# A change to a kernel

A Trainium2 kernel in raw Bass. Each change is traced through the code before it is run; then its result is given, and at the end why.

## The inputs

From the reference program:

~~~python
D_MODEL = 1024
BATCH = 1
SEQ = 1024
DEPTH = 2
DEC_BATCH = 8
DEC_SEQ = 8
PAST_LEN = 1024
PAGE_SIZE = 128
HEAD_DIM = 64
N_EVEN = (DEPTH + 1) // 2
N_ODD = DEPTH // 2
NSA_HEADS = 8
NSA_KV = 2
NSA_REP = NSA_HEADS // NSA_KV
CMP_STRIDE = 16
CMP_BLOCK = 2 * CMP_STRIDE
CMP_HIDDEN = 2 * HEAD_DIM
SEL_BLOCK = 64
N_SELECT = 16
WINDOW = 512
Q_BLOCK = 128
ROPE_DIM = HEAD_DIM // 4
ROPE_THETA = 500000.0
RWKV_HEADS = 8
RWKV_WIDTH = RWKV_HEADS * HEAD_DIM
LORA_W = 64
LORA_A = 64
LORA_G = 128
RWKV_GN_EPS = 64e-5
GLA_HEADS = 4
GLA_DK = D_MODEL // 2 // GLA_HEADS
GLA_DV = D_MODEL // GLA_HEADS
GLA_RANK = 16
GLA_TAU = 16.0
GLA_CHUNK = 64
D_FF = ((8 * D_MODEL // 3 + 255) // 256) * 256
NSA_Q = NSA_HEADS * HEAD_DIM
NSA_KVW = 3 * 2 * NSA_KV * HEAD_DIM
NSA_IN = NSA_Q + NSA_KVW + 3 * NSA_HEADS
RWKV_IN = 3 * RWKV_WIDTH + LORA_W + LORA_A + LORA_G
EVEN_IN = NSA_IN + RWKV_IN
MIX_WIDTH = NSA_Q + RWKV_WIDTH
GLA_KW = GLA_HEADS * GLA_DK
GLA_VW = GLA_HEADS * GLA_DV
~~~

The reference program's inputs, by name, type and shape:

~~~text
x_prompt: float32 [1, 1024, 1024]
x_sample: float32 [8, 8, 1024]
cache_nsa_kv: float32 [1, 80, 128, 4, 2, 64]
cache_nsa_win: float32 [1, 8, 512, 2, 2, 64]
state_rwkv: float32 [1, 8, 8, 64, 64]
state_rwkv_shift: float32 [1, 8, 1792]
state_gla: float32 [1, 8, 4, 128, 256]
page_table: int32 [8, 8]
norm_mix: float32 [2, 1024]
norm_ffn: float32 [2, 1024]
w_in_even: float32 [1, 1024, 3096]
nsa_qnorm: float32 [1, 64]
nsa_knorm: float32 [1, 3, 64]
cmp_w1: float32 [1, 2, 32, 64, 128]
cmp_w2: float32 [1, 2, 128, 64]
cmp_pe: float32 [1, 2, 32, 64]
rwkv_mu: float32 [1, 1792]
rwkv_w0: float32 [1, 512]
rwkv_wB: float32 [1, 64, 512]
rwkv_a0: float32 [1, 512]
rwkv_aB: float32 [1, 64, 512]
rwkv_gB: float32 [1, 128, 512]
rwkv_kk: float32 [1, 512]
rwkv_ka: float32 [1, 512]
rwkv_rk: float32 [1, 8, 64]
rwkv_ln_w: float32 [1, 512]
rwkv_ln_b: float32 [1, 512]
w_out_even: float32 [1, 1024, 1024]
w_in_odd: float32 [1, 1024, 3088]
gla_gate_up: float32 [1, 16, 512]
gla_gate_b: float32 [1, 512]
gla_norm: float32 [1, 256]
w_out_odd: float32 [1, 1024, 1024]
ffn_gate: float32 [2, 1024, 2816]
ffn_up: float32 [2, 1024, 2816]
ffn_down: float32 [2, 2816, 1024]
~~~

## The kernel

This version passes the check below. Parts that the changes do not touch are left out, as marked.

~~~python
from contextlib import ExitStack
import numpy as np
import concourse.bass as bass
from concourse import mybir
F32 = mybir.dt.float32
F32R = mybir.dt.float32r
I32 = mybir.dt.int32
BF16 = mybir.dt.bfloat16
ALU = mybir.AluOpType
ACT = mybir.ActivationFunctionType
AX = mybir.AxisListType.X
ds = bass.ds
P = 128
D = 1024
KT = D // P
# ... lines 16 to 81 left out
    def next(self, engine, n=1):
# ... lines 83 to 85 left out
class Signal(Counted):
    def __init__(self, nc, ctx, name):
        Counted.__init__(self, ctx.enter_context(nc.semaphore(name)))
def signals(nc, ctx, prefix, listed):
    return names(**{n: Signal(nc, ctx, prefix + n) for n in listed.split()})
def allocate(nc, ctx):
# ... lines 92 to 100 left out
    low = ctx.enter_context(nc.sbuf_tensor("resid_low", [P, KT, TOK], F32R))
    g = names(nc=nc, param=param, col=col, resid=resid, resid_low=low, mean=sb("mean", [P, P]))
# ... lines 103 to 111 left out
def allocate_mixer(g, ctx, shapes):
# ... lines 113 to 124 left out
    if layer == 0:
        ctx.enter_context(g.nc.sbuf_tensor("act_place", [P, KT, TOK], F32))
# ... lines 127 to 154 left out
FF_SEMS = "early high both " \
# ... lines 156 to 166 left out
def output_and_feed_forward(g, layer, act_in, waiting, held, w_out, gain, w_gate, w_up, w_down, hid, const_size, resid_from, resid_to, win_to, win_from):
# ... lines 168 to 170 left out
    with ExitStack() as ctx:
        def at(n, offset, shape, dt=F32):
            with ExitStack() as own:
                if offset:
                    own.enter_context(nc.sbuf_tensor(f"{name}{n}_before", [P, offset], F32))
                return own.enter_context(nc.sbuf_tensor(name + n, shape, dt))
# ... lines 177 to 214 left out
        early, high, both = (Counted(x) for x in (fs.early, fs.high, fs.both))
# ... lines 216 to 338 left out
        def _(pool):
            def low_out(i):
                pool.wait_ge(hi, i + 1)
                k = 2 if i == 0 else 0
                if k:
                    early.mark(pool.tensor_tensor(wl[0][:, 0:k, :], loaded(0)[:, 0:k, :], wh[0][:, 0:k, :].bitcast(F32), ALU.subtract))
                pool.tensor_tensor(wl[i % 2][:, k:KT, :], loaded(i)[:, k:KT, :], wh[i % 2][:, k:KT, :].bitcast(F32), ALU.subtract).then_inc(lo, 1)
# ... lines 346 to 435 left out
        def _(act):
# ... lines 437 to 506 left out
            for k in range(begun):
                if layer == 1:
                    act.wait_ge(g.acts_here[k], 16)
                high.mark(act.activation(ah[k][:, :], act_in[:, k, :], ACT.Copy))
            high_out(0)
            for k in range(begun, KT):
# ... lines 513 to 516 left out
                high.mark(act.activation(ah[k][:, :], act_in[:, k, :], ACT.Copy))
# ... lines 518 to 613 left out
        def _(dve):
            def subtract(to, x, y):
                return dve.tensor_tensor(to, x, y, ALU.subtract)
# ... lines 617 to 629 left out
            def set_difference(j):
                subtract(block_sum(j, 4), half(j, 1), half(j, 0))
            def set_sums(j):
# ... lines 633 to 636 left out
                dve.scalar_tensor_tensor(a(3), a(4), own, a(6), ALU.mult, ALU.subtract)
                dve.drain()
                dve.scalar_tensor_tensor(a(2), half(j + 4, 0), other, a(3), ALU.mult, ALU.add).then_inc(sums_ready, 1)
            def third_sum(j):
                dve.scalar_tensor_tensor(block_sum(j, 5), half(j, 1), gain[:, j:j + 1], block_sum(j, 6), ALU.mult, ALU.subtract)\
                   .then_inc(sums_ready, 1)
            def opening(j, s):
                dve.wait_ge(set_high[s], j + 1)
                to, high = set_of(j, 1, s), set_of(j, 0, s).bitcast(F32)
                if s in (0, 1, 4):
                    t = j + 4 * (s == 1)
                    x = block_sum(j, 4) if s == 4 else half(t, 0)
                    m = dve.scalar_tensor_tensor(to, x, gain[:, t:t + 1], high, ALU.mult, ALU.subtract)
                else:
                    m = subtract(to, block_sum(j, s), high)
                m.then_inc(set_low[s], 1)
            def next_set(p, s):
                for x, (a, z) in enumerate(zone_parts(p)):
                    dve.wait_ge(set_high[s], 4 + 2 * p + x + 1)
                    m = subtract(part(sets, a, z, 1, s), part(sets_raw, a, z, 1, s), part(sets, a, z, 0, s).bitcast(F32))
                m.then_inc(set_low[s], 1)
            def quarter_sums(n):
# ... lines 659 to 664 left out
                subtract(to[2], a21, a11)
                dve.drain()
                subtract(to[0], a11, to[1])
                dve.drain()
                dve.tensor_tensor(to[3], a12, to[0], ALU.add).then_inc(summed, 1)
            def low_quarters(n, f):
# ... lines 671 to 673 left out
                subtract(ql[f][:, 0:k, :], x, qh[f][:, 0:k, :].bitcast(F32)).then_inc(quarter_low[f], 1)
            def low_sum(n, i):
                k = len(zones(n))
                dve.wait_ge(sum_high, 4 * n + i + 1)
                subtract(sl[:, i, 0:k, :], sum_of(n, i), sh[:, i, 0:k, :].bitcast(F32)).then_inc(sum_low, 1)
# ... lines 679 to 703 left out
            def turn(i):
# ... lines 705 to 709 left out
                subtract(turned[:, 2, :], quarter(ups, 1), quarter(ups, 0))
                subtract(turned[:, 3, :], quarter(ups, 1), quarter(ups, 3))
                dve.drain()
                subtract(turned[:, 1, :], turned[:, 2, :], quarter(ups, 3))
# ... lines 714 to 718 left out
            for k in range(KT):
                high.next(dve)
                if layer == 1 and k == 5:
                    dve.wait_ge(lo, 2)
                both.mark(subtract(al[k][:, :], act_in[:, k, :], ah[k][:, :].bitcast(F32)))
# ... lines 724 to 857 left out
def nsa_project(g, d, rw, c):
# ... lines 859 to 865 left out
    with ExitStack() as ctx:
# ... lines 867 to 983 left out
        def _(dve):
# ... lines 985 to 1006 left out
            for t, R in tiles:
# ... lines 1008 to 1033 left out
                dve.tensor_tensor(v[:, :, 0:8], rot[0:R, 0], rot[0:R, 1], ALU.subtract)
# ... lines 1035 to 1727 left out
def rwkv_mix(g, d, late):
    nc = g.nc
    with ExitStack() as ctx:
# ... lines 1731 to 1740 left out
        b = names(
# ... lines 1742 to 1757 left out
            low=sb("low", [P, 4, 64]), lowi=sb("lowi", [P, 4, 64]),
# ... lines 1759 to 1773 left out
def rwkv_mixed(dve, g, b, i, x, out):
# ... lines 1775 to 1777 left out
    dve.tensor_tensor(o8[:, :, 1:8], x8[:, :, 0:7], x8[:, :, 1:8], ALU.subtract)
    dve.tensor_tensor(o8[:, :, 0:1], b.shift[:, i, :].unsqueeze(2), x8[:, :, 0:1], ALU.subtract)
# ... lines 1780 to 1782 left out
def rwkv_features(g, d, b, s, w_here, small, st_here, sq, rs):
# ... lines 1784 to 1791 left out
    with nc.Block() as block:
# ... lines 1793 to 1899 left out
        def _(dve):
            ar = lambda which: b.ar[0][:, :, which, :]
            chunked = lambda x: x.rearrange("p (c t) -> p c t", t=64)
            def mixed(x):
# ... lines 1904 to 1907 left out
                dve.tensor_tensor(out[:, 1:NP], y[:, 0:NP - 1], y[:, 1:NP], ALU.subtract)
# ... lines 1909 to 1941 left out
            s.decay_read.mark(dve.tensor_tensor(b.e[:, :], b.cum[:, :], b.lw_[:, :], ALU.subtract))
            s.a_ready.next(dve)
            dve.tensor_scalar(scratch, b.a[:, :], 1.0, col("ka"), ALU.subtract, ALU.mult)
# ... lines 1945 to 1965 left out
def rwkv_heads(g, d, b, s, w_here, st_here, stored, y_stored, filled, taken):
# ... lines 1967 to 2011 left out
    with nc.Block() as block:
# ... lines 2013 to 2033 left out
        def _(pool):
            for j in range(1, 4):
# ... lines 2036 to 2040 left out
                spared.mark(pool.tensor_scalar(b.spare[j % 2], b.a[:, :], 1.0, g.col["ka"][:, j:j + 1], ALU.subtract, ALU.mult))
        @block.tensor
        def _(pe):
# ... lines 2044 to 2067 left out
            def inverse(j, i, level):
# ... lines 2069 to 2081 left out
                for q in range(0, n if level < 6 else 0, 2):
# ... lines 2083 to 2088 left out
                    if level < last:
                        for c, f, to in tiles:
                            pe.matmul(g.ps[to, c % 2, at:at + 64], b.low[f, c, :], up_[f, c, 0, :], start=True, stop=True)
                    for c, f, to in tiles:
                        mm = pe.matmul(g.ps[to, c % 2, at + 64:at + P], b.lowi[f, c, :], up_[f, c, 1, :] if level else g.id2[f, :], start=True, stop=True)
                    if level < last:
                        for c, f, to in tiles:
                            mm = pe.matmul(g.ps[to, 5 + c % 2, at // 2:at // 2 + 64], up_[f, c, 0, :], b.low[f, c, :], start=True, stop=True)
# ... lines 2097 to 2329 left out
        def _(act):
# ... lines 2331 to 2428 left out
            def lower(i, level):
# ... lines 2430 to 2434 left out
                if level < last:
                    s.lowered.mark(act.activation(by_parity(b.low, n), lower_of(n), ACT.Copy))
# ... lines 2437 to 2457 left out
        def _(dve):
            def masks(j, i):
# ... lines 2460 to 2466 left out
                dve.tensor_tensor(b.low[:, 0:n, :], g.ps[:, 6, 0:64 * n].rearrange("p (c t) -> p c t", t=64), over(below), ALU.mult)
                dve.drain()
                dve.tensor_tensor(b.lowi[:, 0:n, :], b.low[:, 0:n, :], over(g.id2), ALU.add)
# ... lines 2470 to 2472 left out
            def inverse(j, i, level):
# ... lines 2474 to 2478 left out
                if level < 6:
                    s.powers.next(dve)
                    if level < last:
                        dve.tensor_copy(by_parity(up_[:, :, :, :].rearrange("p c x t -> p c (x t)"), n), upper_of(n))
                        s.lowered.next(dve)
                        m = dve.tensor_tensor(b.lowi[:, 0:n, :], b.low[:, 0:n, :], g.id2.unsqueeze(1).to_broadcast([P, n, 64]), ALU.add)
# ... lines 2485 to 2519 left out
            def mix(j, what, step):
# ... lines 2521 to 2523 left out
                if step == 0:
                    for c in range(3):
                        consumed(dve, j, f"{what}{c}")
                    dve.tensor_tensor(out[:, 1:NP], x[:, 0:NP - 1], x[:, 1:NP], ALU.subtract)
# ... lines 2528 to 2536 left out
            def beside(j, x):
# ... lines 2538 to 2569 left out
                if j == 0:
# ... lines 2571 to 2573 left out
                    if x == 8:
                        dve.drain()
                        summed.mark(dve.tensor_tensor(b.lw_[:, :], b.cum[:, :], b.lw_[:, :], ALU.subtract))
# ... lines 2577 to 2619 left out
                if j < 2:
# ... lines 2621 to 2623 left out
                    if x == 35:
                        dve.drain()
                        summed.mark(dve.tensor_tensor(b.lw_[:, :], b.cum[:, :], b.lw_[:, :], ALU.subtract))
# ... lines 2627 to 2654 left out
GLA_SLOTS = 3
def gla_units():
    return ["G"] + [x + str(n) for n in range(4) for x in (("K", "Q", "A", "B") if n == 0 else ("K", "Q", "A", "B", "R", "S"))] + ["R", "S"]
def gla_mix(g, d, const_size):
    nc = g.nc
    with ExitStack() as ctx:
# ... lines 2661 to 2664 left out
        with ExitStack() as first:
            first.enter_context(nc.sbuf_tensor("gl_norm_before", [P, const_size - here_size + 2 * TOK + 16], F32))
# ... lines 2667 to 2672 left out
        b = names(
            stage=two("stage", [P, KT, P]), high=sb("high", [P, GLA_SLOTS, KT, P], F32R), low=sb("low", [P, GLA_SLOTS, KT, P], F32R),
# ... lines 2675 to 2682 left out
        s = names(filled=sem("filled"), taken_a=sem("taken_a"), taken_d=sem("taken_d"), cleared=sem("cleared"), high_done=sem("high_done"), low_done=sem("low_done"))
# ... lines 2684 to 2687 left out
    return b.stage
def gla_heads(g, d, b, s, signal, here, first_here, small, st_here, st_stored, st8_stored, o_stored, rs):
# ... lines 2690 to 2694 left out
    first = "G0 K0 Q0 G1 L0 K1 G2 L1 L2 K2 Q1 Q2 V0 V1 V2 V3 V4 V5 V6 V7 V8 F0 F1 F2 F3 F4 F5 F6 F7 F8"
    middle = ("S0 L0 L1 L2 S1 K0 K1 N0 N1 S2 K2 N2 N3 N4 Q0 S3 Q1 Q2 S4 V0 V1 S5 V2 V3 S6 V4 V5 S7 V6 S8 V7 S9 V8 R0 "
              "R1 F0 F1 R2 F2 F3 R3 F4 F5 R4 F6 F7 F8 R5")
# ... lines 2698 to 2720 left out
        if n >= 4:
            consumed(eng, *order[n - 4])
    def outer_bank(h, t):
        return 2 if h == 3 and t == 9 else 0
    def gate_of(h, y):
        return (b.q, b.k)[y][:, :] if h == 3 else b.gate[:, y, :]
    rows = lambda t: P if t < 8 else NS
    units = gla_units()
    unit = {}
    for h in phases:
        n = h + 1
        if h < 0:
            unit[h, "G"] = units.index("G")
        if n < 4:
            for kind, name in (("K", "K"), ("Q", "Q"), ("V", "A")):
                unit[h, kind] = units.index(f"{name}{n}")
        if 0 <= h < 4:
            unit[h, "R"] = units.index(f"R{h + 1}") if h < 3 else len(units) - 2
    def weights(u):
        name, to = units[u], b.stage[u % 2]
        n = int(name[1]) if len(name) > 1 else 4
        if name == "G":
            return to[:, :, 64:80], d.w_gla_gd
        if name[0] in "QK":
            return to[:, :, :], d.w_gla_qk[n + 4 * (name[0] == "K")]
        if name[0] in "AB":
            o = P * (name[0] == "B")
            return to[:, :, :], d.w_gla_v[n, :, :, o:o + P]
        return to[:, :, :], d.w_gla_r[2 * (n - 1) + (name[0] == "S")]
    def used(eng, u):
        name = units[u]
        n = int(name[1]) if len(name) > 1 else 4
        if name == "G":
            full(eng, -1, "G2")
        elif name[0] in "KQ":
            full(eng, n - 1, name[0] + "2")
        elif name[0] in "AB":
            full(eng, n - 1, "V8")
        else:
            full(eng, n - 1, "R2" if name[0] == "R" else "R5")
    def next_units(h, x):
        first_of = 6 * h + 5
        listed = {(-1, "G2"): [3], (-1, "K2"): [4], (-1, "Q2"): [5], (-1, "V8"): [6, 7]}
        if h >= 0 and h < 3:
            listed |= {(h, "K2"): [first_of + 3], (h, "Q2"): [first_of + 4], (h, "V8"): [first_of + 5, first_of + 6],
                       (h, "R2"): [first_of + 7], (h, "R5"): [first_of + 8] if h < 2 else []}
        return [u for u in listed.get((h, x), []) if u < len(units)]
    with nc.Block() as block:
        @block.sync
        def _(sp):
            sp.wait_ge(s.cleared, 1)
            for u in range(2):
                sp.dma_start(*weights(u)).then_inc(first_here[u], 16)
            sp.dma_start(b.up[64:80, :], d.gate_up).then_inc(small, 16)
            sp.dma_start(g.const[:, :], d.const[:, 0:g.const.shape[1]]).then_inc(g.const_here, 16)
            sp.dma_start(b.st8[:, :, :], d.sgla[0]).then_inc(st_here, 16)
            for h in phases:
                q = h - 1
                if 0 <= q < 3:
                    consumed(sp, h, "N4")
                    sp.dma_start(d.gla_out[:, 2 * q:2 * q + 2, :], b.gate[:, :, :]).then_inc(o_stored, 16)
                if h == 3:
                    full(sp, 3, "R5")
                    sp.wait_ge(s.low_done, len(units))
                    for t in range(2):
                        sp.dma_start(b.stage[t][:, :, :], d.w_out_odd[OUT_ORDER[t]]).then_inc(g.out_here[t], 16)
                    for k in range(6):
                        if k % 2 == 0:
                            sp.wait_ge(o_stored, 16 * (k // 2 + 1))
                        sp.dma_start(g.act[:, k, :], d.gla_out[:, k, :]).then_inc(g.acts_here[k], 16)
                if 0 <= h < 4:
                    state.next(sp, 16)
                    sp.dma_start(d.gl_p[h], b.st[:, h, :]).then_inc(st_stored, 16)
                    state.next(sp, 2)
                    sp.dma_start(d.gl_s[h], b.st8[:, :, :]).then_inc(st8_stored, 16)
                if 0 <= h < 3:
                    sp.wait_ge(st8_stored, 16 * (h + 1))
                    sp.dma_start(b.st8[:, :, :], d.sgla[h + 1]).then_inc(st_here, 16)
            sp.wait_ge(st_stored, 64)
            sp.wait_ge(st8_stored, 64)
# ... lines 2801 to 2819 stand in the diff
                for x in sequence(h):
                    if x == "F8":
                        pool.wait_ge(keys.sem, n + 1)
                        if n:
                            pool.wait_ge(o_ready.sem, 9 * n)
                        qe8_ready.mark(pool.tensor_tensor(b.qe8[:, :, :], b.qe[n % 2][:, NP:TOK].unsqueeze(1).to_broadcast([P, NB, NS]), g.bcol, ALU.mult))
                        consumed(pool, h, "F8")
                        if n:
                            pool.wait_ge(outer.sem, 10 * n)
# ... lines 2829 to 2835 stand in the diff
                mm.then_inc(s.filled, 1)
            xh, xl = g.act_high, g.resid_low
            split = lambda u: (b.high[:, u % GLA_SLOTS, :, :], b.low[:, u % GLA_SLOTS, :, :])
            def dense(h, x, u, c, out, opening=False):
                o, n = CH[c]
                wh, wl = split(u)
                free(pe, h, x)
                pe.wait_ge(s.low_done, u + 1)
                for k in range(KT):
                    if opening:
                        norm.normed.next(pe)
                    for i, (w, act) in enumerate(((wh, xh), (wl, xh), (wh, xl))):
                        mm = pe.matmul(out[:, 0:n], w[:, k, :], act[:, k, o:o + n], start=(k == 0 and i == 0), stop=(k == KT - 1 and i == 2))
                done(mm)
            def values(h, x, t, out):
                u = unit[h, "V"]
                i = u % GLA_SLOTS
                wh, wl = b.high[:, i:i + 2, :, :], b.low[:, i:i + 2, :, :]
                tok = slice(t * P, t * P + P) if t < 8 else slice(TOK - P, TOK)
                free(pe, h, x)
                pe.wait_ge(s.low_done, u + 2)
                for k in range(KT):
                    for j, (act, w) in enumerate(((xh, wh), (xh, wl), (xl, wh))):
                        mm = pe.matmul(out[:, 0:256].rearrange("p (a n) -> p a n", a=2), act[:, k, tok], w[:, :, k, :],
                                       start=(k == 0 and j == 0), stop=(k == KT - 1 and j == 2))
                done(mm)
            def products_out(h, t):
                v, at, qe = b.v, b.at, b.qe[h % 2]
                out = g.ps[:, 2 + (9 * h + t) % 2, 0:256]
                if 9 * h + t >= 2:
                    o_out.next(pe)
                if t < 8:
                    two = [slice(64 * c, 64 * c + 64) for c in range(2)]
                    for hr in two:
                        pe.matmul(out[hr, :], at[hr, t, :], v[hr, t, :], start=True, stop=False)
                    for c, hr in enumerate(two):
                        mm = pe.matmul(out[hr, :], qe[:, t * P + 64 * c:t * P + 64 * c + 64], b.st[:, (2 * t + c + h) % 4, :], start=False, stop=True)
                else:
                    pe.matmul(out[0:NS, :], at[0:NS, 8, :], v[0:NS, 8, :], start=True, stop=False)
                    pe.wait_ge(st_here, 16 * (h + 1))
                    qe8_ready.next(pe)
                    for r in range(NB):
                        mm = pe.matmul(out[0:NS, :], b.qe8[:, r, :], b.st8[:, r, :], start=False, stop=(r == NB - 1))
                o_ready.mark(mm)
            def step(h, t):
                if t == 0:
                    consumed(pe, h - 1, "F8")
                    consumed(pe, h - 1, "V8")
                if t < 8:
                    if t >= 1:
                        state.next(pe, 2)
                    elif h >= 1:
                        state.next(pe)
                    for c in range(2):
                        hr = slice(64 * c, 64 * c + 64)
                        mm = pe.matmul(g.ps[:, c, 0:256], b.kt[hr, t, :], b.v[hr, t, :], start=True, stop=True)
                    outer.mark(mm)
                    if t >= 1:
                        products_out(h, t - 1)
                if t == 8:
                    state.next(pe, 2)
                    products_out(h, 7)
                    products_out(h, 8)
                    kt8_ready.next(pe)
                if t == 9 and h < 3:
                    state.next(pe)
                if t == 9 and h == 3:
                    o_out.next(pe, 2)
                if t >= 8:
                    for r in range(4 * (t - 8), 4 * (t - 8) + 4):
                        mm = pe.matmul(g.ps[:, outer_bank(h, t) + r % 4 // 2, 256 * (r % 2):256 * (r % 2) + 256], b.kt8[:, r, :], b.v[0:NS, 8, :], start=True, stop=True)
                    outer.mark(mm)
            norm.next_squared.next(pe, KT)
            norm.next_summed.next(pe, KT - 2)
            for c, (o, n) in enumerate(CH):
                pe.matmul(g.ps[:, c, 0:n], g.mean[:, :], g.next_sum[:, o:o + n], start=True, stop=False)
                pe.matmul(g.ps[:, c, 0:n], g.mean[:, :], g.next_square[:, o:o + n], start=False, stop=True).then_inc(norm.mean_ready.sem, 1)
            spare_products(pe, g.ps[:, 7, 0:256], g.mean[:, :], g.next_sum[:, 0:256], 10)
            for h in phases:
                n, q = h + 1, h - 1
# ... lines 2916 to 2960 left out
        def _(act):
# ... lines 2962 to 2979 left out
            def high(u):
                act.wait_ge(*((first_here[u], 16) if u < 2 else (here[u % 2], 16 * (u // 2))))
                if u >= GLA_SLOTS:
                    used(act, u - GLA_SLOTS)
                    act.wait_ge(s.low_done, u - GLA_SLOTS + 1)
                act.activation(b.high[:, u % GLA_SLOTS, :, :], b.stage[u % 2][:, :, :], ACT.Copy).then_inc(s.high_done, 1)
# ... lines 2986 to 2991 left out
            high(0)
            rounded(0, early)
            high(1)
            rounded(0, late)
            high(2)
# ... lines 2997 to 2999 left out
            for h in phases:
                n, q = h + 1, h - 1
                for x in sequence(h):
# ... lines 3003 to 3052 left out
                    for u in next_units(h, x):
                        high(u)
        @block.vector
        def _(dve):
            def took(m):
                m.then_inc(s.taken_d, 1)
            def step(h, t):
                dec = b.dec[h % 2]
                if t == 8:
                    o_ready.next(dve, 2)
                    dve.tensor_tensor(b.st8[:, :, :], b.st8[:, :, :], dec[:, 16:24].unsqueeze(2).to_broadcast([P, NB, 256]), ALU.mult)
                    if h == 3:
                        scale(3)
                    dve.drain()
                outer.next(dve)
                if t < 8:
                    for c in range(2):
                        n = 2 * t + c
                        if c == 1 and t >= 1:
                            o_ready.next(dve)
                        if c == 0 and t == 1 and h >= 1:
                            dve.wait_ge(st_stored, 16 * h)
                        dve.drain()
                        state.mark(dve.scalar_tensor_tensor(b.st[:, (n + 1 + h) % 4, :], b.st[:, (n + h) % 4, :], dec[:, n:n + 1],
                                                            g.ps[:, c, 0:256], ALU.mult, ALU.add))
                if t >= 8:
                    y = b.st8[:, 4 * (t - 8):4 * (t - 8) + 4, :].rearrange("p (a q) t -> p a (q t)", q=2)
                    c = outer_bank(h, t)
                    state.mark(dve.tensor_tensor(y, y, g.ps[:, c:c + 2, :], ALU.add))
            def scale(q):
                raw = b.raw[q % 2]
                rooted.next(dve)
                dve.reciprocal(b.root[:, 0:8], b.root[:, 0:8])
                dve.reciprocal(b.root[0:NS, 8:9], b.root[0:NS, 8:9])
                dve.drain()
                for y in range(2):
                    part = raw[:, 4 * y:4 * y + 4, :]
                    scaled.mark(dve.tensor_tensor(part, part, b.root[:, 4 * y:4 * y + 4].unsqueeze(2).to_broadcast([P, 4, 256]), ALU.mult))
                scaled.mark(dve.tensor_scalar(raw[0:NS, 8, :], raw[0:NS, 8, :], b.root[0:NS, 8:9], None, ALU.mult))
            def gated(h, t):
                q = h - 1
                ps = bank(h, f"N{t}")
                if t == 0:
                    consumed(dve, q, "R5")
                full(dve, h, f"N{t}")
                to = b.gate if q < 3 else g.act[:, 6:8, :]
                if t < 4:
                    y, tok = t // 2, slice(512 * (t % 2), 512 * (t % 2) + 512)
                    m = dve.scalar_tensor_tensor(to[:, y, tok], ps, g.col["gn"][:, y:y + 1], gate_of(q, y)[:, tok], ALU.mult, ALU.mult)
                else:
                    for y in range(2):
                        m = dve.scalar_tensor_tensor(to[:, y, NP:TOK], ps[:, NS * y:NS * y + NS], g.col["gn"][:, y:y + 1], gate_of(q, y)[:, NP:TOK],
                                                     ALU.mult, ALU.mult)
                took(m)
            def logs(n):
                dve.drain()
                dve.tensor_scalar(b.kd[:, :], b.cum[:, :], 0.0, None, ALU.min)
                soft.next(dve)
                dve.drain()
                dve.tensor_tensor(b.kd[:, :], b.kd[:, :], b.e[:, :], ALU.subtract)
                dve.drain()
                dve.tensor_scalar(b.kd[:, :], b.kd[:, :], 1.0 / 16.0, None, ALU.mult)
                dve.drain()
                dve.tensor_tensor_scan(b.cum[:, :], g.scan, b.kd[:, :], 0.0, ALU.mult, ALU.add)
                dve.drain()
                cp, cs = b.cum[:, 0:NP].rearrange("p (c t) -> p c t", t=64), b.cum[:, NP:TOK].rearrange("p (c t) -> p c t", t=8)
                for i, (a, z) in enumerate(((31, 3), (63, 7))):
                    dve.tensor_copy(b.ref[:, i, 0:16].unsqueeze(2), cp[:, :, a:a + 1])
                    dve.tensor_copy(b.ref[:, i, 16:24].unsqueeze(2), cs[:, :, z:z + 1])
            def shifts():
                dve.drain()
                for i, sign, to in ((0, 1, b.qs), (0, -1, b.ks), (1, -1, b.kd)):
                    for lo, hi, size in ((0, NP, 64), (NP, TOK, 8)):
                        x = b.cum[:, lo:hi].rearrange("p (c t) -> p c t", t=size)
                        y = to[:, lo:hi].rearrange("p (c t) -> p c t", t=size)
                        r = b.ref[:, i, 0:16] if lo == 0 else b.ref[:, i, 16:24]
                        r = r.unsqueeze(2).to_broadcast([P, (hi - lo) // size, size])
                        m = dve.tensor_tensor(y, x, r, ALU.subtract) if sign > 0 else dve.tensor_tensor(y, r, x, ALU.subtract)
                shifted.mark(m)
            def weighted(h, n):
                exped.next(dve)
                consumed(dve, h, "Q2")
# ... lines 3135 to 3140 stand in the diff
                dve.drain()
# ... lines 3142 to 3147 stand in the diff
                    if k >= 1:
# ... lines 3149 to 3154 stand in the diff
                n, q = h + 1, h - 1
                for x in sequence(h):
                    kind, t = x[0], int(x[1])
                    if kind == "S":
                        step(h, t)
                    if x == "S0" and q >= 0:
                        scale(q)
                    if kind == "N":
                        gated(h, t)
                    if kind == "L":
                        o, m = CH[t]
                        full(dve, h, x)
# ... lines 3167 to 3172 stand in the diff
                    if x == "V1":
                        weighted(h, n)
                    if x == "S9" and 0 <= h < 3:
                        dve.memset(b.st[:, (h + 1) % 4, :], 0.0)
                    if kind == "F":
                        R = rows(t)
                        full(dve, h, x)
                        if t == 0 and n >= 1:
                            dve.wait_ge(o_ready.sem, 9 * n)
                        dve.tensor_tensor(b.at[0:R, t, :], bank(h, x)[0:R, 0:64], (g.upto if t < 8 else g.upto8)[0:R, :], ALU.mult)
                        took(dve.tensor_copy(b.kt[0:R, t, :], bank(h, x)[0:R, P:2 * P]))
def program(nc, d, shapes):
    const_size = sum(int(np.prod(v[1:])) for v in shapes.values())
    with ExitStack() as ctx:
        g = allocate(nc, ctx)
        g.spilled = nc.dram_tensor("spilled_tokens", (P, KT, TOK), F32, kind="Internal").ap()
        g.parked = nc.dram_tensor("parked_tokens", (P, KT, TOK), F32, kind="Internal").ap()
        hid = nc.dram_tensor("hidden_sets", (PAIRS, 7, P, HALF), F32, kind="Internal").ap()
        load_inputs(g, d)
        for layer in range(2):
            g.layer = layer
            with ExitStack() as mixer:
                m = allocate_mixer(g, mixer, shapes if layer == 0 else {n: shapes[n] for n in GLA_CONST})
                m.norms = 2 * layer
                held = None
                if layer == 0:
                    with ExitStack() as nsa:
                        with ExitStack() as late:
                            rw = rwkv_mix(m, d, late)
                            nsa_layer_buffers(m, nsa)
                            c = compress_buffers(m, nsa)
                            nsa_project(m, d, rw, c)
                        nsa_compress(m, d, c)
                        sample_buffers(m, nsa)
                        nsa_prompt(m, d)
                        nsa_sample(m, d)
                else:
                    m.ff_ids = g.ff_ids
                    held = gla_mix(m, d, const_size)
            if layer == 0:
                used = set(nc.free_semaphores)
                g.ff_sems = feed_forward_signals(nc, ctx)
                g.ff_ids = sorted(used - set(nc.free_semaphores))
            g.norms = 2 * layer + 1
            output_and_feed_forward(g, layer, m.act, d.rwkv_out, held, (d.w_out_even, d.w_out_odd)[layer],
                                    g.col["ffn"][:, KT * layer:KT * layer + KT], d.wg[layer], d.wu[layer], d.wd[layer], hid, const_size, (d.x, g.spilled)[layer], (g.spilled, d.y)[layer], d.win_rows, d.cache_win_rows)
        finish_stores(g)
def finish_stores(g):
    with g.nc.Block() as block:
        @block.sync
        def _(sp):
            sp.wait_ge(g.window_copied, NB * 16)
            sp.wait_ge(g.resid_stored, 2 * KT * 16)
def pack(inp):
    inp = {k: np.asarray(v) for k, v in inp.items()}
    out = {}
    def weight(w, n):
        a, b = w.shape
        return np.ascontiguousarray(w.reshape(a // P, P, b // n, n).transpose(2, 1, 0, 3))
    def column(v):
        return v.reshape(-1, P).T
    x = np.concatenate([inp["x_prompt"].reshape(NP, D), inp["x_sample"].reshape(NS, D)])
    out["x"] = np.ascontiguousarray(x.T.reshape(KT, P, TOK).transpose(1, 0, 2))
    out["const"] = np.concatenate([v.reshape(P, -1) for v in _constants().values()], axis=1)
    w = inp["w_in_even"][0]
    q = w[:, 0:512].reshape(D, 2, 4, HD).transpose(0, 2, 1, 3).reshape(D, 512)
    kv = w[:, 512:1280].reshape(D, 3, 2, P)
    nsa = np.concatenate([q, kv[:, :, 0].reshape(D, 384), kv[:, :, 1].reshape(D, 384), w[:, 1280:1304]], axis=1)
    out["w_nsa"] = np.ascontiguousarray(nsa.reshape(KT, P, NSAW).transpose(1, 0, 2))
    order = np.concatenate([np.arange(1536, 1792)] + [np.arange(P) + 512 * s + P * j for j in range(4) for s in range(3)])
    out["w_rwkv"] = weight(w[:, 1304:][:, order], P)
    out["qk_gain"] = np.concatenate([np.tile(inp["nsa_qnorm"][0], 8), np.tile(inp["nsa_knorm"][0][:, None, :], (1, 2, 1)).reshape(-1)])
    out["cmp_w1"] = np.ascontiguousarray(inp["cmp_w1"][0].reshape(2, 16, P, P).transpose(2, 0, 1, 3))
    out["cmp_w2"] = np.ascontiguousarray(inp["cmp_w2"][0].transpose(1, 0, 2))
    out["cmp_pe"] = np.ascontiguousarray(inp["cmp_pe"][0].reshape(2, 16, P).transpose(2, 0, 1))
    cache = inp["cache_nsa_kv"][0]
    out["cache_cmp"] = np.ascontiguousarray(cache[:, :, 0:2].reshape(80, 64, 2, 2, 2, HD).transpose(0, 2, 5, 3, 4, 1).reshape(80, P, 4, 64))
    out["cache_slc"] = np.ascontiguousarray(np.concatenate([cache[:, :, 2].reshape(80, P, P).transpose(0, 2, 1), cache[:, :, 3].reshape(80, P, P)], axis=2))
    win = inp["cache_nsa_win"][0].reshape(NB, 4, P, 2, P)
    out["cache_win"] = np.ascontiguousarray(np.concatenate([win[:, :, :, 0].transpose(0, 3, 1, 2), win[:, :, :, 1].transpose(0, 2, 1, 3)], axis=3))
# ... lines 3253 to 3302 left out
~~~

## The check

Each version is built for the chip and then run in the instruction-level simulator with its race detector on. The run must end, and the outputs must be finite and agree with the reference within bounds. A version can fail by a data race, a semaphore race, a deadlock, NaN or inf, wrong values, a read of memory that it has not written, or a refusal by the build. The simulator fills memory that was never written with NaN and refuses most reads of bytes that still belong to an earlier tile. The race detector takes semaphore waits and drains, with what follows from them, as order. Queue order serves between TensorE's matmuls and transposes, except in the row-tile case below; on another engine it does not order a compute instruction's write after an earlier compute instruction's read, whatever the distance. It also counts as data races, when nothing orders them, two engines on one PSUM bank and 32-partition quadrant, reads included; two matmuls from different row tiles of one tiling mode into one bank and quadrant; and two Pool instructions in which different Q7 cores both read or both write the same 16 partitions, the cores being counted from each operand's start partition. A wait on an engine's compute instruction covers its earlier compute instructions. Most reads of SBUF or PSUM bytes last written under another tensor's name are refused, padding included.

## Change 1, to the kernel above

~~~diff
--- before.py
+++ after.py
@@ -2801,19 +2801,14 @@
             sp.wait_ge(o_stored, 48)
         @block.gpsimd
         def _(pool):
-            def low(u):
-                pool.wait_ge(s.high_done, u + 1)
-                if u >= GLA_SLOTS:
-                    used(pool, u - GLA_SLOTS)
-                pool.tensor_tensor(b.low[:, u % GLA_SLOTS, :, :], b.stage[u % 2][:, :, :], b.high[:, u % GLA_SLOTS, :, :].bitcast(F32), ALU.subtract)\
-                    .then_inc(s.low_done, 1)
+            def load_behind(u):
                 if u + 2 < len(units):
                     pool.wait_ge(s.low_done, u + 1)
                     pool.dma_start(*weights(u + 2)).then_inc(here[u % 2], 16)
             clear_signals(pool, g.ff_ids)
             pool.memset(b.stage[0][:, :, :], 0.0).then_inc(s.cleared, 1)
             for u in range(GLA_SLOTS):
-                low(u)
+                load_behind(u)
             pool.wait_ge(g.const_here, 32)
             for h in phases:
                 n = h + 1
@@ -2829,7 +2824,7 @@
                         kt8_ready.mark(pool.tensor_tensor(b.kt8, b.kt[0:NS, 8, :].unsqueeze(1).to_broadcast([NS, NB, P]),
                                                           g.brow[0:NS, :].unsqueeze(2).to_broadcast([NS, NB, P]), ALU.mult))
                     for u in next_units(h, x):
-                        low(u)
+                        load_behind(u)
         @block.tensor
         def _(pe):
             def done(mm):
@@ -3135,6 +3130,16 @@
                 for src, to in ((b.q, b.qs), (b.k, b.ks), (b.k, b.kd), (b.q, b.qe[n % 2][:, :])):
                     m = dve.tensor_tensor(to, to, src[:, :], ALU.mult)
                 keys.mark(m)
+            def low(u):
+                dve.wait_ge(s.high_done, u + 1)
+                if u >= GLA_SLOTS:
+                    used(dve, u - GLA_SLOTS)
+                dve.tensor_tensor(b.low[:, u % GLA_SLOTS, :, :], b.stage[u % 2][:, :, :], b.high[:, u % GLA_SLOTS, :, :].bitcast(F32), ALU.subtract)\
+                   .then_inc(s.low_done, 1)
+            def lows(h, x):
+                if x in ("F1", "F4"):
+                    return next_units(h, "V8")[x == "F4":][:1]
+                return next_units(h, x) if x != "V8" else []
             for c, (o, n) in enumerate(CH):
                 dve.wait_ge(norm.root_ready.sem, 3 * g.norms + c + 1)
                 dve.reciprocal(rs[:, c, 0:n], rs[:, c, 0:n])
@@ -3142,6 +3147,10 @@
                 if c == 0:
                     dve.wait_ge(g.resid_stored, 16 * KT)
                 for k in range(KT + 1):
+                    if c == 0 and k == 2:
+                        low(0)
+                    if c == 0 and k == KT - 1:
+                        low(1)
                     if k < KT:
                         signal.drafted.mark(dve.scalar_tensor_tensor(b.draft[:, k, 0:n], g.resid[:, k, o:o + n], gain[:, k:k + 1], rs[:, c, 0:n],
                                                                      ALU.mult, ALU.mult))
@@ -3149,6 +3158,8 @@
                         signal.rounded.next(dve)
                         norm.normed.mark(dve.tensor_tensor(g.resid_low[:, k - 1, o:o + n], b.draft[:, k - 1, 0:n],
                                                            g.act_high[:, k - 1, o:o + n].bitcast(F32), ALU.subtract))
+                if c == 0:
+                    low(2)
             dve.wait_ge(g.const_here, 32)
             dve.memset(b.st[:, 0, :], 0.0)
             for h in phases:
@@ -3167,6 +3178,8 @@
                         if t == 0 and n >= 1:
                             dve.wait_ge(exped.sem, n)
                         took(dve.tensor_scalar(b.cum[:, o:o + m], bank(h, x)[:, 0:m], g.col["gb"][:, n:n + 1], None, ALU.add))
+                    for u in lows(h, x):
+                        low(u)
                     if x == ("N4" if h in (1, 2) else "K2"):
                         logs(n)
                         shifts()
~~~

### Trace

1. The hunks, in order.
 - Pool: `low(u)` becomes `load_behind(u)`. It loses the wait on `s.high_done`, the `used` wait and the subtract that raised `s.low_done`. It keeps the wait on `s.low_done` and the DMA into `b.stage[u % 2]`.
 - Pool prologue and phase loop: the call is renamed, still over `range(GLA_SLOTS)` and `next_units(h, x)`.
 - DVE: new `low(u)` (reads `b.stage`, `b.high`; writes `b.low`; raises `low_done`) and `lows(h, x)`, which moves the V8 units to F1 and F4.
 - DVE norm loop: `low(0)` at k = 2 and `low(1)` at k = 7 of c = 0; `low(2)` after c = 0.
 - DVE phase loop: `for u in lows(h, x): low(u)` after the L part, before `logs`.

2. Legality of the new instruction. `dve.tensor_tensor(b.low[...], b.stage[...], b.high[...].bitcast(F32), ALU.subtract)` has operands [128, 8, 128] in SBUF, all from partition 0. Both inputs start in the same quadrant, so the hang described by the Trainium skill's VectorE page does not arise. The F32R output is the form that `g.resid_low` already receives from this engine. No size changes. This closes.

3. The unit table. `gla_units()` gives 0 G, 1 K0, 2 Q0, 3 A0, 4 B0, 5 K1, 6 Q1, 7 A1, 8 B1, 9 R1, 10 S1, 11 K2, 12 Q2, 13 A2, 14 B2, 15 R2, 16 S2, 17 K3, 18 Q3, and so on up to 24. Slots of `b.high` and `b.low` are u % 3; stages are u % 2.

4. Prologue: can DVE and ACT wait on each other? ACT runs `high(0)`, `rounded(0, early)`, `high(1)`, `rounded(0, late)`, `high(2)`.
 - `low(0)` at k = 2 needs `high_done` 1, and `high(0)` waits only for `first_here[0]`.
 - `low(1)` at k = 7 comes before draft 7, so it is safe if `early` omits chunk 7. The definitions of `early` and `late` are left out, so this cannot be settled.
 - `low(2)` comes after all c = 0 dblock. `high(2)` waits for `here[0]` at 16, from `load_behind(0)`, which needs `low_done` 1, already raised at k = 2.
 Apart from the unseen lists, the cycle is absent.

5. Does the lost Pool wait on `high_done` expose ACT's read of a stage? Pool waits for `low_done` u + 1 and then refills `stage[u % 2]`. DVE raises that count after `dve.wait_ge(s.high_done, u + 1)`, so ACT's read is covered by transitivity. This holds exactly when the (u + 1)th increment of `low_done` is the one made by `low(u)`. The DVE call order must therefore be 0, 1, 2, 3, ... without exception.

6. Call order in phase -1. `first` has G2, K2, Q2, V8, F0 to F8. The lists give G2: 3, K2: 4, Q2: 5, then F1: 6 and F4: 7. The order is 3, 4, 5, 6, 7. Slot reuse is guarded by `used(dve, u - GLA_SLOTS)`: unit 3 waits for G2, unit 4 for K2, unit 5 for Q2, units 6 and 7 for V8. Pool, held at V8 until F1 and F4, needs only DVE progress through F1 and F4, whose printed parts wait for no Pool work. At K2, `low(4)` stands before `logs` and needs ACT's `high(4)`. ACT's own K2 work is left out, so any cycle there is unseen.

7. Call order in phase 0. `first_of` = 5, so K2: [8], Q2: [9], V8: [10, 11], R2: [12], R5: [13]. The end of `middle` reads `V8 R0 R1 F0 F1 R2 F2 F3 R3 F4 F5 R4 F6 F7 F8 R5`; the body of `sequence` is left out, but this string is the printed order and phase 0 has both R and F work (`unit[h, "R"]` for 0 <= h < 4, K2/V8/R2/R5 listed for h = 0). DVE then calls:
 - F1: `next_units(0, "V8")[0:][:1]` = [10];
 - R2: `next_units(0, "R2")` = [12];
 - F4: `next_units(0, "V8")[1:][:1]` = [11];
 - R5: [13].
 The order is 10, 12, 11, 13. The requirement of step 5 is broken.

8. Can `low(12)` really run before `low(11)`, or does a wait hold it?
 - It needs `high_done` >= 13. ACT issues `high(10)` and `high(11)` at V8 and `high(12)` at R2.
 - `high(11)` waits for `here[1]` at 80; the DMA for unit 11 followed `low_done` 10.
 - `high(12)` waits for `here[0]` at 96, `used(9)` (full R2) and `low_done` >= 10. The DMA for unit 12 is issued by `load_behind(10)` once `low_done` is 11, that is after `low(10)` at F1.
 Nothing in these waits needs `low(11)`. DVE passes, writes `b.low` slot 0 and raises `low_done` from 11 to 12.

9. Who is released by that 12? Pool at V8 runs `load_behind(10)` and then `load_behind(11)`. The second does `pool.wait_ge(s.low_done, 12)` and then `pool.dma_start(*weights(13)).then_inc(here[1], 16)`, which writes `b.stage[1]`. Unit 11 is still in `b.stage[1]`. DVE's `low(11)` reads `b.stage[1]` only at F4, after R2, F2, F3 and R3 on its queue.

10. Does another wait order that read and the DMA? `low(11)` waits for `high_done` >= 12, already met, and for full V8 through `used(dve, 8)`. Neither names `here[1]` or the DMA. The DMA waits only for increment 12, made by the earlier `low(12)`, and a semaphore from an earlier DVE instruction says nothing about a later one. Reader and writer are unordered: a data race on all of `b.stage[1]`. If the DMA lands first, unit 11's low part is unit 13's weights minus unit 11's high part.

11. Further places. Phases 1 and 2 repeat the swap: 16, 18, 17 in phase 1 and 22, 24, 23 in phase 2. Phase 1 refills stage 1 with unit 19 before `low(17)`. In phase 2, `load_behind(23)` issues no DMA as 25 is past the table. The total of `low_done` still reaches 25, so SP's `s.low_done, len(units)` wait is met. PE's wait for unit 11, `low_done` 12, is also met early.

12. Is it a semaphore race instead? All increments of `low_done` come from one engine in queue order, so each value is reached by a fixed instruction. The value merely belongs to the wrong unit. What is unordered is the memory access.

13. Weighing. The swap at R2 between F1 and F4 follows from the printed order and happens in every run that reaches phase 0. The unseen ACT lines of steps 4 and 6 leave a small chance of an earlier hang. Wrong values could follow the overwritten stage, but the detector should meet the unordered DMA write and DVE read first. The forecast is a data race on `b.stage[1]`, between the DMA of unit 13 and `low(11)`.

Verdict before the run: it fails with a data race (chance of passing: 4 in 100).

### Result

The version failed with a data race.

~~~text
RaceCondition: Single-core race (core 0)
WRITE(gl_stage1) without proper synchronization with prior op READ(gl_stage1) which is DVE instruction #2553, but this WRITE is only synchronized with DVE instructions through #2548. The current op is SDMA packets on SWDGE queue 0 (qPoolDynamic) engines 0,1,2,3,4,5,6,7,8,9,10,11,12,13,14,15 (#109 on engine 0).
Prior Instruction I-30452 : DVE TensorTensor wait:S[gl_filled]>=48 out=[dt.float32r@gl_low_set+2048:[[3072, 128], [1, 1024]]] in=[dt.float32@gl_stage1_set:[[1024, 128], [1, 1024]], dt.float32@gl_high_set+2048:[[3072, 128], [1, 1024]]] op=AluOpType.subtract  update:S[gl_low_done]++1
Current Instruction I-26596 :  PL DMACopy wait:S[gl_low_done]>=12 out=[dt.float32@gl_stage1_set:[[1024, 128], [128, 8], [1, 128]]] in=[dt.float32@in_w_gla_v_set+524288:[[256, 1024], [1, 1], [1, 128]]] queue=qPoolDynamic mode=Copy oob_is_err=True cce_op=AluOpType.bypass single_packet=False ant_dge_precooked=False  update:S[gl_here1]+=16
~~~

## Trying a fix

Steps 7 to 10 already found this fault. The DMA into `gl_stage1`, waiting for `gl_low_done` >= 12, loads unit 13 (`in_w_gla_v_set+524288`, two blocks of 262144). DVE #2553 is `low(11)`, slot 2 by `gl_low_set+2048`. `low(12)` raised count 12. The repair restores unit order in phases 0, 1 and 2.

~~~diff
--- before.py
+++ after.py
@@ -3138,6 +3138,8 @@
                    .then_inc(s.low_done, 1)
             def lows(h, x):
-                if x in ("F1", "F4"):
-                    return next_units(h, "V8")[x == "F4":][:1]
+                if x == "F1":
+                    return next_units(h, "V8")[:1]
+                if x == ("F4" if h < 0 else "R2"):
+                    return next_units(h, "V8")[1:] + next_units(h, x)
                 return next_units(h, x) if x != "V8" else []
             for c, (o, n) in enumerate(CH):
~~~

DVE now calls 10, 11, 12, 13 in phase 0, then 14 to 19 and 20 to 24, so each `low_done` count belongs to its unit and the refill of `gl_stage1` waits for its last reader. Every unit still appears once, giving 25. At R2, `low(11)` needs only `high(11)`, which `low(12)` already needed through ACT's order, so a new deadlock is unlikely. The main risk is a fault in later phases that the early stop hid. Chance of passing: 84 in 100.

The patched version passed the check.

The patched version passed in the simulator (it was not run on a chip), which confirms the cause. The patch cures the fault: it moves only the second V8 unit, from F4 to R2 in phases 0, 1 and 2, and gives up that later place. Phase -1 keeps F1 and F4. The orders that the try gives for phases 1 and 2 rest on the left-out body of `sequence`. The forecast's "needs only `high(11)`" is false: `low(11)` also waits for full V8 through `used(dve, 8)`, as `low(10)` does through `used(dve, 7)`.

## Why change 1 failed

`low_done` is a bare count, and Pool takes count u + 1 to mean that `low(u)` has run, so DVE's calls must follow the unit table. Before the change, Pool did both the subtract and the load in one list order, waiting for its own count between them. On a chip, too, nothing makes the DMA wait for `low(11)`, and unit 11's low part could be formed from unit 13's weights.

The trace in hindsight. The forecast was right. Step 7 decided it, by reading F1, R2, F4 in `middle` and writing "10, 12, 11, 13"; steps 8 to 10 named the pair of accesses.

Two phrases are too strong. Step 5 says that the cover of ACT's read holds "exactly when" counts match units. The twelfth count comes from `low(12)`, which has waited for `high_done` 13, so ACT's read in `high(11)` stays covered even in the failing order; it is DVE's own read in `low(11)` that needs the match. Step 11 says that phase 1 "refills stage 1 with unit 19 before `low(17)`". `load_behind(17)` needs only count 18, given by `low(18)`, so the two are unordered and neither order is fixed; that run stopped before phase 1.

Steps 4 and 6 rested on left-out ACT lines (`early`, `late`, ACT's K2 work), and step 7 on the unseen body of `sequence`. The failing run reached phase 0, so the prologue and phase -1 did not hang, and the reported pair bears out the order of step 7. The wait of PE that step 11 finds met early is mended in the patched version too, since count 12 again comes from `low(11)`.

To carry over. When work that raises a counting semaphore moves, to another engine or to another place in a queue, list the order in which the increments are then made through every phase, and compare it with the unit that each waiter takes its count to mean.
